# A change to a kernel

A Trainium2 kernel in raw Bass. Each change is traced through the code before it is run; then its result is given, and at the end why.

## The inputs

From the reference program:

~~~python
D_MODEL = 1024
BATCH = 1
SEQ = 1024
DEPTH = 1
HEAD_DIM = 64
ATTN_HEADS = 8
ATTN_W = ATTN_HEADS * HEAD_DIM
CONV_W = 256
MEM_HEADS = 4
MEM_W = MEM_HEADS * HEAD_DIM
MIX_W = ATTN_W + CONV_W + MEM_W
N_MEM = 256
DILATED_PATTERNS = ((128, 1), (512, 4), (2048, 16))
ROPE_THETA = 500000.0
ROT_DIM = HEAD_DIM // 4
CONV_K = 31
FFN_CONV_K = 3
D_FF = 2816
IN_COLS = 3 * ATTN_W + 2 * CONV_W + MEM_W
SPLITS = (ATTN_W, 2 * ATTN_W, 3 * ATTN_W, 3 * ATTN_W + 2 * CONV_W)
NORM_EPS = 1e-6
NEG_INF = -1e30
GRID_W = 64
CTX_LEN = 256
ROPE_THETA_2 = 10000.0
F32 = jnp.float32
A_HEADS = 4
A_QK = HEAD_DIM
A_V = 2 * HEAD_DIM
A_QBLOCK = 128
B_HEADS = 4
B_DK = HEAD_DIM // 2
B_DV = HEAD_DIM
B_GATE_RANK = 16
B_GATE_TAU = 16.0
B_CHUNK = 64
C_HEADS = 4
C_DH = HEAD_DIM
NA_ROWS = 8
NA_COLS = 16
A_WIDTH = A_HEADS * A_V
B_WIDTH = B_HEADS * B_DV
C_WIDTH = C_HEADS * C_DH
MIX_WIDTH = A_WIDTH + B_WIDTH + C_WIDTH
IN_WIDTH = sum(IN_SIZES)
N_GROUPS = 4
EXPERTS_PER_GROUP = 8
TOP_K = 2
def setup_inputs(seed=0):
    out = dict(first_inputs(seed))
    for name, value in second_inputs(seed + 1).items():
        if name != "x":
            out[name + "_2"] = value
    return out
def setup_inputs(seed=0):
    import zlib
    import numpy as np
    out = dict(_drawn_inputs(seed))
    spreads = {}
    factors = {'mix_norm_g': 5.757,
     'mem_norm_g': 8.0,
     'q_norm_g': 8.0,
     'k_norm_g': 8.0,
     'mq_norm_g': 8.0,
     'mk_norm_g': 8.0,
     'conv_dw_b': 4.134,
     'conv_ln_g': 5.199,
     'conv_ln_b': 6.263,
     'ffn_norm_g': 3.53,
     'ffn_dw_b': 3.458,
     'b_mod_2': 2.802,
     'norm1_g_2': 8.0,
     'norm2_g_2': 5.651,
     'diff_lambda_2': 4.728,
     'diff_sub_g_2': 43.133,
     'gla_w_decay_2': 3.892,
     'gla_b_decay_2': 8.0,
     'gla_norm_g_2': 8.0,
     'na_rel_bias_2': 64.0,
     'b_router_group_2': 8.0,
     'b_router_expert_2': 27.761,
     'final_g_2': 8.823}
    for name, (base, spread) in spreads.items():
        noise = np.random.default_rng([zlib.crc32(name.encode()), seed]).standard_normal(out[name].shape)
        drawn = base * np.exp(spread * noise) if base else spread * noise
        out[name] = jnp.asarray(drawn.astype(out[name].dtype))
    for name, factor in factors.items():
        out[name] = (out[name] * factor).astype(out[name].dtype)
    return out
~~~

## The kernel

This version passes the check below. Parts that the changes do not touch are left out, as marked.

~~~python
from contextlib import ExitStack
import numpy as np
import concourse.bass as bass
from concourse import mybir
F32 = mybir.dt.float32
I32 = mybir.dt.int32
U32 = mybir.dt.uint32
U8 = mybir.dt.uint8
ACT = mybir.ActivationFunctionType
ALU = mybir.AluOpType
AX = mybir.AxisListType
P = 128
T = 1024
D = 1024
KD = D // P
NMEM = 256
NCTX = 256
FF = 2816
KF = FF // P
# ... lines 20 to 25 stand in the diff
class Phase:
    def __init__(self, nc, tag):
        self.nc, self.tag, self.ctx, self.sems = nc, tag, ExitStack(), []
    def __enter__(self):
        return self
    def __exit__(self, *e):
        self.nc.clear_and_free_semaphores(self.sems)
        self.nc.all_engine_barrier(sem_only=True)
        return self.ctx.__exit__(*e)
    def sb(self, name, shape, dt=F32):
        return self.ctx.enter_context(self.nc.sbuf_tensor(f"{self.tag}_{name}", shape, dt))
    def ps(self, name, shape, dt=F32):
        return self.ctx.enter_context(self.nc.psum_tensor(f"{self.tag}_{name}", shape, dt))
    def sem(self, name):
        self.sems.append(self.nc.alloc_semaphore(f"{self.tag}_{name}"))
        return self.sems[-1]
class Steps:
    def __init__(self, eng, sem):
        self.eng, self.sem, self.n, self.i, self.k = eng, sem, 0, None, 0
# ... lines 45 to 63 left out
class Weights:
    def __init__(self, nc, sb, tag, w_dram, K, count, first=0):
# ... lines 66 to 68 left out
        self.ready = [nc.alloc_semaphore(f"{tag}_w_ready{u}") for u in range(self.R)]
# ... lines 70 to 81 left out
        for dst, src, sem in self.copies:
            sp.dma_start(dst, src).then_inc(sem, 16)
def attention(nc, tag, cst, pairs, q, keys, v, KT, diff=None, scratch=None, ahead=None):
# ... lines 85 to 102 left out
    with Phase(nc, tag) as ph:
# ... lines 104 to 122 left out
        s_ready, max_ready, p_ready, d_ready = (ph.sem(s) for s in ("s_ready", "max_ready", "p_ready", "d_ready"))
        t_ready, t_free, o_ready, o_free, step = (ph.sem(s) for s in ("t_ready", "t_free", "o_ready", "o_free", "step"))
        half_done = ph.sem("half_done") if packed else None
        with nc.Block() as block:
# ... lines 127 to 131 left out
            def _(pe):
# ... lines 133 to 150 left out
                def turn(i, which):
                    for g in which:
                        group, j = groups[g], i * ng + g
                        if g == 0 or (diff is None and group[0][0] != groups[g - 1][0][0]):
                            pe.wait_ge(d_ready, i + 1)
# ... lines 156 to 161 left out
                def values(j, part=0, of=1):
                    m = j // 2
                    if part == 0:
                        pe.wait_ge(t_free, (4 * j + 4) * ng)
                        if j >= PO:
                            pe.wait_ge(o_free, j - PO + 1)
                    o = o_banks[j % PO]
                    for x in range(seen):
                        if not part * seen < (x + 1) * of <= (part + 1) * seen:
                            continue
                        for u in range(heads):
                            M = P // heads
                            mm = nc.tensor.matmul(o[M * u:M * u + M, :], v[:, x, m * P + M * u:m * P + M * u + M],
                                                  probT[j % PT][:, u, x, :], start=(x == 0), stop=(x == seen - 1))
                    if part == of - 1:
                        mm.then_inc(o_ready, 1)
# ... lines 178 to 256 left out
def dilated_attention(nc, din, cst, pairs, q, k, v, y_dram, y_filled):
# ... lines 258 to 262 left out
    with Phase(nc, "a1") as ph:
# ... lines 264 to 281 left out
        with nc.Block() as block:
# ... lines 283 to 295 left out
            def _(pe):
# ... lines 297 to 325 left out
                def values(j, part=0, of=1):
                    m, half = j // 2, j % 2
                    if part == 0:
                        pe.wait_ge(t_free, 8 * j + 8)
                        if j == 0:
                            pe.wait_ge(vc_in, 16 * 16)
                        if j >= 2:
                            pe.wait_ge(o_free, j - 1)
                    for y, (kind, a, b) in enumerate(parts):
                        if not part * len(parts) <= y * of < (part + 1) * len(parts):
                            continue
                        for u in range(2):
                            mine = probT[:, j % PT, u].rearrange("p t n -> p (t n)").rearrange("p (x n) -> p x n", n=P)
                            o = o_ps[64 * u:64 * u + 64, j % 2, :]
                            f = slice(m * P + 64 * u, m * P + 64 * u + 64)
                            if kind == "class":
                                lhsT, rhs = vc[:, a, b, f], mine[:, 2 + b:16:4, 32 * a:32 * a + 32]
                                o = o.rearrange("p (t n) -> p t n", t=4)[:, :, 32 * a:32 * a + 32]
                            else:
                                first, end = max(4 * a - 3, 0), min(4 * a + 1, 14)
                                lhsT, rhs = v[:, (4 * half + a) % tiles, f], mine[:, first:end:3, :]
                                o = o[:, max(a - 1, 0) * P:min(a + 1, 4) * P]
                            mm = nc.tensor.matmul(o, lhsT, rhs, start=(y == 0), stop=(y == len(parts) - 1))
                    if part == of - 1:
                        mm.then_inc(o_ready, 1)
# ... lines 351 to 430 left out
def near_attention(nc, din, cst, q, k, kx, v2, vn, bias, bias_in, scratch, ahead, other, other_den, gain):
# ... lines 432 to 439 left out
    with Phase(nc, "an") as ph:
# ... lines 441 to 455 left out
        with nc.Block() as block:
# ... lines 457 to 474 left out
            def _(pe):
# ... lines 476 to 504 left out
                def values(j, part=0, of=1):
                    m, R = j // 2, j % 2
                    if part == 0:
                        pe.wait_ge(t_free, 12 * j + 12)
                        if j == 0:
                            pe.wait_ge(vn_in, 16 * 16)
                        if j >= 1:
                            pe.wait_ge(o_free, j)
                    for y, (kind, a, b) in enumerate(parts):
                        if not part * len(parts) <= y * of < (part + 1) * len(parts):
                            continue
                        for u in range(2):
                            o, f = o_ps[64 * u:64 * u + 64, :], slice(m * P + 64 * u, m * P + 64 * u + 64)
                            if kind == "ctx":
                                lhsT, rhs = v[:, TT + b, f], probT[:, j % PT, u, :, a * P:(a + 1) * P]
                            else:
                                lhsT = vn[:, 4 * (a // 2) + R + b, 256 * (a % 2) + f.start:256 * (a % 2) + f.stop]
                                rhs = probT[:, j % PT, u, a, b * P:(b + 1) * P]
                                o = o[:, a * P:(a + 1) * P]
                            mm = nc.tensor.matmul(o, lhsT, rhs, start=(y == 0), stop=(y == len(parts) - 1))
                    if part == of - 1:
                        mm.then_inc(o_ready, 1)
# ... lines 527 to 659 left out
def front(nc, din, cst, pack, vec, vecs, n, proj, conv, km, v, vm, big20, spare):
# ... lines 661 to 673 left out
    with Phase(nc, tag) as ph:
# ... lines 675 to 697 left out
        acc = ph.ps("acc", [P, 2, T])
# ... lines 699 to 707 left out
        product_done, copied, added, weights_added, tokens_added = (ph.sem(x) for x in (
# ... lines 709 to 748 left out
        with nc.Block() as block:
# ... lines 750 to 809 left out
            def _(pe):
# ... lines 811 to 857 left out
                def rows(j):
                    kind, t = tiles[j]
# ... lines 860 to 968 left out
            def _(act):
# ... lines 970 to 994 left out
                def keep_rows(j):
                    kind, t = tiles[j]
# ... lines 997 to 1082 left out
            def _(dve):
                st = Steps(dve, step)
                V = nc.vector
                def keep(j):
                    kind, c = tiles[j]
# ... lines 1088 to 1170 left out
                B11, B12, B21, B22 = b11, b12, b21, b22
                t1, t2, t3, t4 = (token_sums_of[x] for x in ("t1", "t2", "t3", "t4"))
                def weight_sum(p, name):
                    a11, a12, a21, a22, s1 = (quarter(p, x) for x in ("a11", "a12", "a21", "a22", "s1"))
# ... lines 1175 to 1193 left out
                def assemble(p, step_):
# ... lines 1195 to 1198 left out
                    def add(out, old, kind):
                        dve.wait_ge(product_done, before + KINDS.index(kind) + 1)
                        V.tensor_tensor(out, old, bank(before + KINDS.index(kind)), ALU.add).then_inc(added, 1)
# ... lines 1202 to 1274 left out
                V.tensor_tensor(t1, B12, B11, ALU.subtract).then_inc(tokens_added, 1)
                dve.wait_ge(tokens_added, 1)
                V.tensor_tensor(t2, B22, t1, ALU.subtract).then_inc(tokens_added, 1)
                V.tensor_tensor(t3, B22, B12, ALU.subtract).then_inc(tokens_added, 1)
# ... lines 1279 to 1318 left out
                dve.sem_inc(S_free, 1)
# ... lines 1320 to 1324 left out
                for c in range(2):
                    V.scalar_tensor_tensor(out=conv[:, c, :], in0=conv[:, c, :], scalar=vecs["ln_g"][:, c:c + 1],
                                           in1=ssum[:], op0=ALU.mult, op1=ALU.mult).then_inc(ln_done, 1)
                norm("m", 1)
                invert("km")
# ... lines 1330 to 1336 stand in the diff
    items = [("po", j) for j in range(n_po)] + [("f", 0, 0), ("tok",), ("f", 0, 1), ("rstd",)]
    pos = {x: p for p, x in enumerate(items)}
    by_act = [x[0] in ("tok", "rstd") for x in items]
    with Phase(nc, tag) as ph:
        low = V[:, KF * P:KF * P + 4 * T].rearrange("p (k t) -> p k t", k=4)
# ... lines 1342 to 1347 left out
        wp, wp_ready = po.w, po.ready
        ph.sems += wp_ready
        flat = wp[:].rearrange("p r k n -> p (r k n)")
        mixed = [hidden[:, 4:8, :], hidden[:, 12:16, :]]
        po_B = [[x[:, :, y * BANK:(y + 1) * BANK] for y in range(2)] for x in mixed]
        po_T = [hidden[:, x:x + 2, :].rearrange("p a (b n) -> p (a b) n", b=2) for x in (8, 10, 16, 18)]
        po_S = [[hidden[:, 2 * x + y // 2, y % 2 * BANK:(y % 2 + 1) * BANK].rearrange("p (k n) -> p k n", k=4) for y in range(4)]
                for x in range(2)]
        po_P = [hidden[:, 20, x * BANK:(x + 1) * BANK] for x in range(2)]
        po_U = [hidden[:, 21, x * BANK:(x + 1) * BANK] for x in range(2)]
        first_half, last_half = slice(0, BANK), slice(BANK, T)
# ... lines 1359 to 1366 stand in the diff
        end = KF * P + 4 * T
        wsum = [[V[:, a * BANK:(a + 1) * BANK] for a in range(4)],
                [low[:, 2, BANK:2 * BANK], V[:, 4 * BANK:5 * BANK], low[:, 3, BANK:2 * BANK], V[:, end:end + BANK]]]
        wsum = [[x.rearrange("p (k n) -> p k n", k=4) for x in row] for row in wsum]
        up_ready = [ph.sem("up_ready0"), ph.sem("up_ready1")]
        done, dve_kept, act_kept, scaled, squared, sum_added, tok_ready, tok_inverted, rstd_ready, step = (ph.sem(s) for s in (
            "done", "dve_kept", "act_kept", "scaled", "squared", "sum_added", "tok_ready", "tok_inverted", "rstd_ready", "step"))
        middle, conved, silu_done, hid_done = (ph.sem(s) for s in ("middle", "conved", "silu_done", "hid_done"))
# ... lines 1375 to 1384 left out
        def product_done(i, j):
            return 2 + 7 * (i - 1) + j + 1
# ... lines 1387 to 1395 left out
        def wait_product_kept(eng, i, j):
            if j == 0:
                eng.wait_ge(p1_kept, i)
            else:
                eng.wait_ge(product_kept, 6 * (i - 1) + j)
        with nc.Block() as block:
            @block.sync
            def _(sp):
                def load_up(i):
                    if i == 1:
                        sp.wait_ge(sum_added, KD)
                    if i >= 2:
                        sp.wait_ge(hid_done, i - 1)
# ... lines 1409 to 1412 left out
                    sp.dma_start(wp[:, j % 4], din["w_out"][j].rearrange("p (k n) -> p k n", k=KD)).then_inc(wp_ready[j % 4], 16)
                for k in range(KD):
                    sp.wait_ge(dve_kept, k + 1)
# ... lines 1416 to 1424 stand in the diff
            def _(pe):
                def begin(x):
# ... lines 1427 to 1477 left out
                for i in range(1, n_up):
# ... lines 1479 to 1482 left out
                    for j, (wj, bj) in enumerate(products):
                        q = 7 * (i - 1) + j
                        if q >= 8:
                            wait_product_kept(pe, *divmod(q - 8 + 7, 7))
# ... lines 1487 to 1490 left out
                            if i == 1:
                                pe.wait_ge(tsum_ready, 1)
# ... lines 1493 to 1498 stand in the diff
                    act.wait_ge(po_done, 7 * m + 1)
                    nc.scalar.activation(po_P[m % 2], po_bank(m, 0), ACT.Copy).then_inc(po_first, 1)
# ... lines 1501 to 1514 left out
                for i in range(n_up):
                    taps = up[:, i % 2, W:W + 8]
                    if i:
                        act.wait_ge(done, product_done(i, 0))
# ... lines 1519 to 1521 left out
                    for s in range(2):
                        if i:
                            act.wait_ge(raw_ready, 2 * (i - 1) + s + 1)
                        else:
                            wait_kept(act, pos["f", i, s])
                        if i:
                            act.wait_ge(hid_done, i)
# ... lines 1529 to 1534 left out
            def _(dve):
                st = Steps(dve, step)
                V_ = nc.vector
                def add_square(k):
                    dve.wait_ge(squared, k + 1)
                    if k == 0:
                        dve.sem_inc(sum_added, 1)
# ... lines 1542 to 1558 left out
                dve.wait_ge(x_back, 16)
                u, v = po_U
                for m in range(n_po // 2):
# ... lines 1562 to 1581 left out
                    dve.sem_inc(dve_kept, 1)
                    V_.tensor_scalar(n[ca], h[:, ca, :], vecs["ffn_g"][:, ca:ca + 1], None, ALU.mult).then_inc(scaled, 1)
                    st.done(V_.tensor_tensor(h21, h21, v, ALU.add))
                    kept(V_.tensor_tensor(h21, h21, of(6), ALU.subtract), 7)
                    dve.sem_inc(dve_kept, 1)
                    V_.tensor_scalar(n[cb], h[:, cb, :], vecs["ffn_g"][:, cb:cb + 1], None, ALU.mult).then_inc(scaled, 1)
# ... lines 1588 to 1602 left out
                def weight_sums(i):
                    s1, s2, s3, s4 = wsum[i % 2]
                    dve.wait_ge(up_ready[i % 2], 16 * (i // 2 + 1))
                    if i > 2:
                        dve.wait_ge(done, product_done(i - 2, 6))
# ... lines 1608 to 1611 left out
                def assemble(i):
                    first, last = slice(0, BANK), slice(BANK, T)
                    def add(out, j, other, op=ALU.add):
                        dve.wait_ge(done, product_done(i, j))
# ... lines 1616 to 1632 left out
                for i in range(n_up):
# ... lines 1634 to 1636 left out
                    for s in range(2):
# ... lines 1638 to 1647 left out
                                                        scalar=taps[:, 4 * s + 2:4 * s + 3], in1=y[:, s, 0:T - 1],
                                                        op0=ALU.mult, op1=ALU.add))
                        if s == 0:
# ... lines 1651 to 1657 stand in the diff
    TR = TT + 2
    LOW = 7
    n_pair, n_mod = KD // 2, 6 * KD
    down = [(kind, m) for m in range(n_pair) for kind in ("a11", "s1", "s4", "a12")] + [("s2", m) for m in range(n_pair)]
    down += [("a22", 0)] + [("s3", m) for m in range(n_pair)] + [("a22", m) for m in range(1, n_pair)]
    at_down = {x: i for i, x in enumerate(down)}
    n_down = len(down)
# ... lines 1665 to 1674 left out
    pos = {x: p for p, x in enumerate(prods)}
    by_dve = [x[0] == "s" and x[2] > 0 for x in prods]
    first_r = pos["r", 0, 0]
    NR = 6
# ... lines 1679 to 1683 left out
    with Phase(nc, tag) as ph:
# ... lines 1685 to 1695 left out
        wd = [V[:, u * DQ:(u + 1) * DQ] for u in range(5)] + [flat[:, 2 * D:2 * D + DQ]]
        B11, B12, B21, B22 = (hidden[:, y * KH:(y + 1) * KH, x * BANK:(x + 1) * BANK] for y in range(2) for x in range(2))
# ... lines 1698 to 1703 left out
        spare = hidden[:, KF - 1, BANK:T]
        csum, cdiag = spare[:, 0:NCTX], spare[:, NCTX:2 * NCTX].rearrange("p (t n) -> p t n", t=2)
        wr = [x.rearrange("p r t -> p (r t)").rearrange("p (k n) -> p k n", k=KD) for x in (early[:], tail[:])]
# ... lines 1707 to 1719 stand in the diff
        q_ready = [ph.sem(f"q_ready{u}") for u in range(4)]
        r_ready = [[ph.sem(f"r_ready{c}_{k}") for k in range(KD)] for c in range(2)]
        h_stored = ph.sem("h_stored")
# ... lines 1723 to 1737 left out
        def wait_tile(eng, c):
            if c in (8, 9):
                wait_kept(eng, pos["h", c, 0])
# ... lines 1741 to 1749 stand in the diff
            return 2 + m % 2, m // 2 + 1
        def loaded(eng, slot, nth):
            eng.wait_ge(d_ready[slot], 16 * nth)
        with nc.Block() as block:
            @block.sync
            def _(sp):
                def load_down(slot, tile, half):
                    sp.dma_start(wd[slot], din["w_down"][tile][:, half * DQ:(half + 1) * DQ]).then_inc(d_ready[slot], 16)
                def after(kind, m):
                    sp.wait_ge(down_done, at_down[kind, m] + 1)
# ... lines 1760 to 1762 left out
                def swap(y):
                    c = turned[y]
                    wait_tile(sp, c)
                    if y >= 2:
                        sp.wait_ge(swap_free, y - 1)
# ... lines 1768 to 1774 stand in the diff
                load_down(3, 2, 1)
                for m in range(n_pair):
                    after("s1", m)
                    sp.wait_ge(s14_ready, 2 * m + 2)
                    if m + 1 < n_pair:
                        load_down(1, 2 * m + 3, 1)
                    else:
                        load_down(1, 0, 0)
                    after("s4", m)
                    if m + 1 < n_pair:
                        load_down(4, 2 * m + 3, 0)
                    if m + 2 < n_pair:
                        load_down(a11_slot(m)[0], 2 * m + 4, 0)
# ... lines 1788 to 1832 left out
                sp.wait_ge(down_done, n_down)
                sp.dma_start(nctx, din["ctx"]).then_inc(ctx_in, 16)
                sp.wait_ge(prod_done, pos["h", 9, 0] + 1)
# ... lines 1836 to 1859 left out
            def _(pe):
                def begin(x):
                    p = pos[x]
                    if p >= NR:
                        wait_kept(pe, p - NR)
                    else:
                        pe.wait_ge(added, n_down + p - NR + 1)
                    return bank(x)
                def token_sums(x):
# ... lines 1869 to 1871 left out
                    for t in range(4):
                        mm = nc.tensor.matmul(X[:, x, t:t + 1], ssum[:, (4 * x + t) * P:(4 * x + t + 1) * P], cst["ones"][:, 0:1],
                                              start=True, stop=True)
                    mm.then_inc(tok_ready, 1)
                def spread_half(x):
                    pe.wait_ge(tok_inverted, 2 - x)
                    nc.tensor.matmul(X[:, x, :], cst["ones"], diag[:, 4 * x:4 * x + 4, :].rearrange("p t n -> p (t n)"),
                                     start=True, stop=True).then_inc(spread, 1)
                def down_product(kind, m, weights, src):
                    q = at_down[kind, m]
                    if q >= NR:
                        pe.wait_ge(added, q - NR + 1)
                    for k in range(KH):
# ... lines 1885 to 1911 stand in the diff
                loaded(pe, 2, 6)
                down_product("a22", 1, wd[2], B12)
                token_sums(1)
                loaded(pe, 4, 8)
                down_product("a22", 2, wd[4], B12)
                spread_half(1)
                loaded(pe, 0, 7)
                down_product("a22", 3, wd[0], B12)
# ... lines 1920 to 1994 left out
            def _(act):
                def square(e, x0, x1, tile, sem):
# ... lines 1997 to 1999 left out
                    act.dma_start(h_dram[:, tile, x0:x1], h[:, tile, x0:x1]).then_inc(sem, 16)
# ... lines 2001 to 2004 left out
                def shift(x):
                    for k in range(KD):
                        act.wait_ge(scaled, KD * (1 - x) + k + 1)
                        hx = h[:, k, x * BANK:(x + 1) * BANK]
                        nc.scalar.activation(hx, hx, ACT.Identity, bias=mod[:, k, 0:1]).then_inc(normed, 1)
                def keep_half(c, x):
                    act.wait_ge(prod_done, pos["h", c, x] + 1)
                    nc.scalar.activation(pr[:, c, x * BANK:(x + 1) * BANK], bank(("h", c, x)), ACT.Copy).then_inc(act_kept, 1)
                def keep_first(m):
                    act.wait_ge(prod_done, pos["s", m, 0] + 1)
                    nc.scalar.activation(pr[:, pairs[m][1], 0:BANK], bank(("s", m, 0)), ACT.Copy).then_inc(act_kept, 1)
                def keep_context(c):
                    act.wait_ge(prod_done, pos["c", c] + 1)
                    nc.scalar.activation(pc[:, c, :], bank(("c", c))[:, 0:NCTX], ACT.Copy).then_inc(act_kept, 1)
# ... lines 2019 to 2026 left out
                for u, (m, a) in enumerate(units):
                    act.wait_ge(multiplied, u + 1)
                    nc.scalar.activation(prod[:, u % 2, :], prod[:, u % 2, :], ACT.Copy,
                                         accum_out=mod[:, m:m + 1, a]).then_inc(summed, 1)
                    if (m, a + 1) not in units and m + 4 < n_mod:
                        act.dma_start(thin_w[m % 4], din["w_mod"][m + 4]).then_inc(thin_in[m % 4], 16)
                    if u == 8:
                        act.wait_ge(lam_sum, 1)
                        nc.scalar.activation(lam[:], X[:, 0, 0:2], ACT.Exp).then_inc(lam_exp, 1)
                for m in range(n_pair):
                    act.wait_ge(added, at_down["s2", m] + 1)
                    square(m, 0, T, 2 * m, h_stored)
                act.wait_ge(added, at_down["s3", 0] + 1)
                square(4, 0, T, 1, h_stored)
                for x in (1, 0):
                    for m in range(1, n_pair):
                        act.wait_ge(added, at_down["s3" if x else "a22", m] + 1)
# ... lines 2044 to 2054 left out
                nc.scalar.activation(ctok[:], X[:, 0, 0:2], ACT.Sqrt, bias=cst["eps"], scale=1.0 / D).then_inc(tok_root, 1)
# ... lines 2056 to 2081 left out
            def _(dve):
# ... lines 2083 to 2092 left out
                def sums_1_4(m):
                    a11, a12 = a11_slot(m), a12_slot(m)
                    loaded(dve, 4, m + 1)
                    loaded(dve, 1, m + 1)
                    V_.tensor_tensor(wd[1], wd[4], wd[1], ALU.add).then_inc(s14_ready, 1)
# ... lines 2098 to 2101 left out
                    V_.tensor_tensor(wd[4], wd[a12[0]], wd[4], ALU.subtract).then_inc(s14_ready, 1)
                def sum_2(m):
# ... lines 2104 to 2108 left out
                    V_.tensor_tensor(wd[w21], wd[w21], wd[w11], ALU.subtract).then_inc(s2_ready, 1)
                def sum_3(m):
# ... lines 2111 to 2113 left out
                    V_.tensor_tensor(wd[w11], wd[w11], wd[w21], ALU.subtract).then_inc(s3_ready, 1)
                def add(kind, m):
                    q = at_down[kind, m]
                    dve.wait_ge(down_done, q + 1)
# ... lines 2118 to 2132 left out
                def normalize(x):
# ... lines 2134 to 2140 left out
                    for k in range(KD):
# ... lines 2142 to 2146 left out
                        V_.scalar_tensor_tensor(out=hx, in0=hx, scalar=a1[:, k:k + 1], in1=X[:, x, :], op0=ALU.mult,
                                                op1=ALU.mult).then_inc(scaled, 1)
                l = vecs["lam"]
# ... lines 2150 to 2156 stand in the diff
                for m in range(n_pair):
                    thin(16 * m, 4)
                    add("a11", m)
# ... lines 2160 to 2164 left out
                    if m == n_pair - 1:
                        dve.wait_ge(down_done, at_down["s4", m] + 1)
                        V_.tensor_tensor(B22, B22, B12, ALU.subtract).then_inc(turned_b, 1)
                    add("s4", m)
                    thin(16 * m + 12, 4)
                    if m + 1 < n_pair:
# ... lines 2171 to 2177 stand in the diff
                sum_2(2)
                add("s2", 1)
                sum_2(3)
                add("s2", 2)
# ... lines 2182 to 2188 stand in the diff
                add_square(2)
                sum_3(2)
                add("a22", 0)
# ... lines 2192 to 2195 left out
                for a in range(2):
                    st.done(V_.tensor_tensor(mod[:, 0:2 * KD, a], mod[:, 0:2 * KD, a], vecs["b_mod"][:, 0:2 * KD], ALU.add))
                for o, a in ((a1, 0), (ac, 1)):
                    V_.scalar_tensor_tensor(out=o, in0=mod[:, KD:2 * KD, a], scalar=1.0, in1=vecs["g1"], op0=ALU.add,
# ... lines 2200 to 2231 left out
                def weight_sums(m):
# ... lines 2233 to 2236 left out
                    if m >= 2:
                        dve.wait_ge(prod_done, pos["s", m - 2, 5] + 1)
# ... lines 2239 to 2242 left out
                def assemble(m):
# ... lines 2244 to 2248 left out
                    def of(j):
                        dve.wait_ge(prod_done, pos["s", m, j] + 1)
                        return bank(("s", m, j))
                    wait_kept(dve, pos["s", m, 0])
# ... lines 2253 to 2261 left out
                def turn(y):
# ... lines 2263 to 2267 left out
                    dve.sem_inc(swap_free, 1)
                weight_sums(0)
                dve.wait_ge(c_squared, 1)
                V_.tensor_reduce(csum, csq.rearrange("p (k t) -> p t k", k=KD), AX.X, ALU.add).then_inc(c_summed, 1)
# ... lines 2272 to 2302 left out
def gla_and_out(nc, tag, cst, vecs, din, h, h_dram, gate2, others, w, dec_in, wb, xb, pr, pc, rows, V):
# ... lines 2304 to 2312 left out
    with Phase(nc, tag) as ph:
# ... lines 2314 to 2319 left out
        wd = pc[:, 3, :].rearrange("p (d n) -> p d n", d=2)
# ... lines 2321 to 2326 left out
        ps = ph.ps("ps", [P, 8, BANK])
        z_ps = ps[:, 0:6, :].rearrange("p a n -> p (a n)").rearrange("p (d n) -> p d n", d=2)
        ring = [ps[:, 2 * x:2 * x + 2, :] for x in range(2)]
# ... lines 2330 to 2339 left out
        z_ready, read, log_ready, step, own = (ph.sem(s) for s in ("z_ready", "read", "log_ready", "step", "own"))
# ... lines 2341 to 2356 left out
        with nc.Block() as block:
# ... lines 2358 to 2376 left out
            def _(pe):
# ... lines 2378 to 2390 left out
                def unit(n, u):
# ... lines 2392 to 2398 left out
                    X, Y = (q, k) if n == 0 else (pairs[n % 3][:, 0, :], pairs[n % 3][:, 1, :])
# ... lines 2400 to 2550 left out
            def _(dve):
# ... lines 2552 to 2567 left out
                def arguments(n):
# ... lines 2569 to 2572 left out
                    X, Y = (pairs[n % 3][:, x, :].rearrange(half, h=2, m=m) for x in range(2))
# ... lines 2574 to 2683 left out
def route(nc, tag, cst, vecs, din, h, mixed, wb, big, V, mod, a2, r, h2_dram, wu, u_ready, xb, x_ready):
    def m(j):
        return mod[:, j * KD:(j + 1) * KD, 0]
    NR = 7
    n = KD
    with Phase(nc, tag) as ph:
# ... lines 2690 to 2714 left out
        acc = ph.ps("acc", [P, 2, T])
# ... lines 2716 to 2724 left out
        done, half_done, added, squared, sum_added, logits_ready, logits_kept, logits_turned, summed, rooted, rstd_ready = (ph.sem(s) for s in (
            "done", "half_done", "added", "squared", "sum_added", "logits_ready", "logits_kept", "logits_turned", "summed", "rooted", "rstd_ready"))
# ... lines 2727 to 2818 left out
                nc.tensor.matmul(pre_ps, cst["before"], both.rearrange("p t e -> p (t e)"), start=True, stop=False)
# ... lines 2820 to 3010 left out
def experts(nc, tag, cst, din, r, ids, h2_dram, y_dram, y_filled, wu, u_ready, xb, x_ready, y_rows, f, got, y, hid, a2, shift):
    H = 512
    KH = H // P
    PARTS = 2
    with Phase(nc, tag) as ph:
        ph.sems += u_ready + x_ready
        wd = ph.sb("wd", [P, 2, KH, D])
# ... lines 3018 to 3025 left out
        d_ready = [ph.sem("d_ready0"), ph.sem("d_ready1")]
# ... lines 3027 to 3034 left out
        with nc.Block() as block:
            @block.sync
            def _(sp):
# ... lines 3038 to 3044 left out
                def load_down(i, u, block):
                    e = expert_of(sp, r, block)
                    sp.wait_ge(y_done, i * 2 + (u + 1))
                    sp.dma_start(wd[:, u].rearrange("p k n -> p (k n)"), din["w_edown"][bass.ds(e, 1)].rearrange(
                        "a p n -> (a p) n")).then_inc(d_ready[u], 16)
# ... lines 3050 to 3328 left out
def second_block(nc, din, cst, vecs, h, mod, neg_lam, sub_g, pr, pc, v2, vr, o2_first):
    with ExitStack() as ctx:
            def sb(name, shape, dt=F32):
                return ctx.enter_context(nc.sbuf_tensor(name, shape, dt))
            diff_den = sb("diff_den", [P, 4 * TT, 2])
            bias = ctx.enter_context(nc.sbuf_tensor("near_bias", [P, 2, 2, 5 * P], F32))
            bias_in = [ctx.enter_context(nc.semaphore(f"near_in{b}")) for b in range(2)]
# ... lines 3336 to 3341 left out
def experts_block(nc, din, cst, vecs, h, h_dram, mod, a2, big, pc, vr, V, w_o2, dec_in, y_dram, y_filled, out, stack):
    with ExitStack() as outer:
        def keep(name, shape, dt=F32):
            return outer.enter_context(nc.sbuf_tensor(name, shape, dt))
# ... lines 3346 to 3354 left out
        u_ready = [nc.alloc_semaphore(f"{half}_ready{u}") for half in ("gate", "up") for u in range(2)]
        x_ready = [nc.alloc_semaphore("x_ready0"), nc.alloc_semaphore("x_ready1")]
        f = big[:, 0:16, :].rearrange("p (t a) n -> p t a n", a=2)
        got = [nc.alloc_semaphore(f"got{t}") for t in range(TT)]
        with nc.sbuf_tensor("wb", [P, KD, 2 * P], F32) as wb:
# ... lines 3360 to 3372 left out
    before = np.triu(np.ones((P, P)), 1).astype(f)
# ... lines 3374 to 3399 left out
def program(nc, din, out, upto=99):
    small, tables = constants()
    with ExitStack() as ctx:
        def sb(name, shape, dt=F32):
            return ctx.enter_context(nc.sbuf_tensor(name, shape, dt))
        width = sum(a.shape[1] for a in small.values())
        pack = sb("pack", [P, width])
        cst, o = {}, 0
# ... lines 3408 to 3411 left out
        vecs, o = {}, 0
        for name, n in VECS:
            vecs[name] = vec[:, o:o + n]
            o += n
        h = sb("h", [P, KD, T])
# ... lines 3417 to 3423 stand in the diff
        with ExitStack() as stack:
            def inner(name, shape, dt=F32):
                return stack.enter_context(nc.sbuf_tensor(name, shape, dt))
            big = inner("big", [P, KF, T])
            proj, conv = big[:, 0:14, :], big[:, 14:16, :]
            v = big[:, 16:20, :].rearrange("p a n -> p (a n)").rearrange("p (t n) -> p t n", t=TT)
            km = big[:, 20, 0:512].rearrange("p (a n) -> p a n", a=2)
            vm = big[:, 20, 512:1024].rearrange("p (a n) -> p a n", a=2)
            front(nc, din, cst, pack, vec, vecs, h, proj, conv, km, v, vm, big[:, 20, :], big[:, 21, :])
# ... lines 3433 to 3436 left out
            with ExitStack() as short:
                w_po = Weights(nc, lambda name, shape: short.enter_context(nc.sbuf_tensor(name, shape, F32)), "po",
# ... lines 3439 to 3445 stand in the diff
            pr = big[:, 0:17, :]
            pc = flat[:, 17 * T:19 * T].rearrange("p (a n) -> p a n", a=8)
# ... lines 3448 to 3454 stand in the diff
            w_o2_ready = [nc.alloc_semaphore(f"o2_w_ready{u}") for u in range(4)]
            dec_in = nc.alloc_semaphore("dec_in")
            w_dec = flat[:, 17 * T + 6 * P:18 * T].rearrange("p (d n) -> p d n", d=2)
            o2_first = Loads([(w_dec, din["w_dec"], dec_in)] + [(w_o2[u], din["w_out2a"][u].rearrange("p (k n) -> p k n", n=P), w_o2_ready[u]) for u in range(2)])
            second_block(nc, din, cst, vecs, h, mod, neg_lam, sub_g[:], pr, pc, v2, vr, o2_first)
            experts_block(nc, din, cst, vecs, h, h_dram, mod, a2[:], big, pc, vr, V, (w_o2, w_o2_ready), dec_in, y_dram, y_filled, out, stack)
# ... lines 3461 to 3464 left out
def lay_out(x):
# ... lines 3466 to 3474 left out
    v = {"mix_g": col(x["mix_norm_g"][0]), "mem_g": col(x["mem_norm_g"][0]), "ffn_g": col(x["ffn_norm_g"][0]),
         "q_g": np.stack([np.tile(x[g][0], 2) for g, m in (("q_norm_g", 4), ("k_norm_g", 4), ("mq_norm_g", 2))
                          for _ in range(m)], axis=1),
         "mk_g": np.stack([np.tile(x["mk_norm_g"][0], 2)] * 2, axis=1),
# ... lines 3479 to 3494 left out
def more(x, d, v, tables, col, wtiles, wrows):
# ... lines 3496 to 3541 left out
    v.update({"g1": col(x["norm1_g_2"][0]),
              "g2": col(x["norm2_g_2"][0]), "b_mod": col(x["b_mod_2"][0]), "lam": lam,
              "sub_g": np.stack([x["diff_sub_g_2"][0]] * 4, axis=1),
              "gla_g": np.stack([np.tile(x["gla_norm_g_2"][0], 2)] * 2, axis=1),
# ... lines 3546 to 3552 left out
    din = {k: nc.dram_tensor(f"in_{k}", a.shape, mybir.dt.from_np(a.dtype), kind="ExternalInput").ap()
           for k, a in arrays.items()}
# ... lines 3555 to 3559 left out
~~~

## The check

Each version is built for the chip and then run in the instruction-level simulator with its race detector on. The run must end, and the outputs must be finite and agree with the reference within bounds. A version can fail by a data race, a semaphore race, a deadlock, NaN or inf, wrong values, a read of memory that it has not written, or a refusal by the build. The simulator fills memory that was never written with NaN and refuses most reads of bytes that still belong to an earlier tile.

## Change 1, to the kernel above

~~~diff
--- before.py
+++ after.py
@@ -20,6 +20,7 @@
 KH = KF // 2
 DQ = KH * P
 BANK = 512
+FIRST_DOWN = 3
 EPS = 1e-6
 NEG = -1e30
 SCALE = 64.0 ** -0.5
@@ -1330,7 +1331,7 @@
                 rope(1)
                 norm("km", 0)
                 norm("km", 1)
-def mid(nc, din, vecs, cst, h, hidden, po, V, w_down, down_ready, x_back, h_dram, h_back):
+def mid(nc, din, vecs, cst, h, hidden, po, V, w_down, down_ready, x_back, h_dram, h_back, ffn_ps):
     tag = "fm"
     W = KD * 2 * P
     n_po, n_up = KD, KF
@@ -1359,8 +1360,8 @@
         raw = flat[:, 0:2 * T].rearrange("p (s t) -> p s t", s=2)
         y = flat[:, 2 * T:4 * T].rearrange("p (s t) -> p s t", s=2)
         diag = flat[:, 0:T].rearrange("p (t n) -> p t n", t=TT)
-        ring = ph.ps("ring", [P, 4, T])
-        banks = ring[:].rearrange("p r (a n) -> p (r a) n", a=2)
+        banks = ffn_ps[:]
+        ring = banks.rearrange("p (r a) n -> p r (a n)", a=2)
         B = [[x[:, :, y * BANK:(y + 1) * BANK] for y in range(2)] for x in (low, high[:])]
         tsum = [h[:, 2 * a:2 * a + 2, :].rearrange("p a (b n) -> p (a b) n", b=2) for a in range(4)]
         p1, u2 = (low[:, k, BANK:2 * BANK] for k in range(2))
@@ -1416,9 +1417,12 @@
                     sp.dma_start(h_dram[:, k, :], h[:, k, :]).then_inc(h_stored, 16)
                 for i in range(1, n_up):
                     load_up(i)
+                sp.wait_ge(done, product_done(n_up - 2, 6))
+                sp.dma_start(w_down[:, 0:DQ], din["w_down"][0][:, 0:DQ]).then_inc(down_ready[0], 16)
                 sp.wait_ge(done, product_done(n_up - 1, 2))
-                sp.dma_start(w_down[:, 0:DQ], din["w_down"][0][:, 0:DQ]).then_inc(down_ready[0], 16)
                 sp.dma_start(w_down[:, DQ:2 * DQ], din["w_down"][1][:, DQ:2 * DQ]).then_inc(down_ready[1], 16)
+                sp.wait_ge(done, product_done(n_up - 1, 5))
+                sp.dma_start(V[:, 4 * DQ:5 * DQ], din["w_down"][1][:, 0:DQ]).then_inc(down_ready[4], 16)
                 sp.wait_ge(done, product_done(n_up - 1, 6))
                 sp.dma_start(h[:], h_dram).then_inc(h_back, 16)
             @block.tensor
@@ -1493,6 +1497,14 @@
                         for k in range(4):
                             mm = nc.tensor.matmul(bank(i, j), wj[:, k, :], bj[:, k, :], start=(k == 0), stop=(k == 3))
                         mm.then_inc(done, 1)
+                q = 7 * (n_up - 1)
+                assert q % 8 == FIRST_DOWN
+                wait_product_kept(pe, *divmod(q - 8 + 7, 7))
+                pe.wait_ge(down_ready[0], 16)
+                pe.wait_ge(hid_done, KH)
+                for k in range(KH):
+                    nc.tensor.matmul(banks[:, FIRST_DOWN, :], w_down[:, k * P:(k + 1) * P], hidden[:, k, 0:BANK], start=(k == 0),
+                                     stop=(k == KH - 1))
             @block.scalar
             def _(act):
                 def keep_first(m):
@@ -1651,7 +1663,10 @@
                             dve.sem_inc(conved, 1)
                     dve.wait_ge(silu_done, i + 1)
                     V_.tensor_tensor(hidden[:, i, :], y[:, 0, :], y[:, 1, :], ALU.mult).then_inc(hid_done, 1)
-def down_and_in(nc, din, vecs, cst, h, hidden, V, down_ready, mod, gains, lam_out, pr, pc, v2, vr, h_dram, h_back):
+                    if i >= KH:
+                        k = i - KH
+                        V_.tensor_tensor(hidden[:, k, last_half], hidden[:, k, last_half], hidden[:, k, first_half], ALU.subtract)
+def down_and_in(nc, din, vecs, cst, h, hidden, V, down_ready, mod, gains, lam_out, pr, pc, v2, vr, h_dram, h_back, ffn_ps):
     tag = "dn"
     a1, ac, a2, shc = gains
     neg_lam, sub_g = lam_out
@@ -1707,13 +1722,11 @@
         cos, sin = c_rows[:, 0, :], c_rows[:, 1, :]
         partner = sq
         nctx = vr[:, 0:TT, :].rearrange("p t n -> p (t n)").rearrange("p (k t) -> p k t", k=KD)
-        acc = ph.ps("acc", [P, 2, 3 * BANK])
-        banks = acc[:].rearrange("p s (a n) -> p (s a) n", a=3)
-        X = ph.ps("X", [P, 2, BANK])
+        banks, X = ffn_ps[:, 0:NR, :], ffn_ps[:, NR:, :]
         c_in, trig_in, ctx_in = (ph.sem(s) for s in ("c_in", "trig_in", "ctx_in"))
         thin_in = [ph.sem(f"thin_in{g}") for g in range(4)]
-        d_ready = down_ready + [ph.sem(f"d_ready{u}") for u in range(2, 6)]
-        ph.sems += down_ready
+        d_ready = [down_ready[u] if u in down_ready else ph.sem(f"d_ready{u}") for u in range(6)]
+        ph.sems += down_ready.values()
         down_done, added, turned_b, s14_ready, s2_ready, s3_ready = (ph.sem(s) for s in (
             "down_done", "added", "turned_b", "s14_ready", "s2_ready", "s3_ready"))
         lam_prod, lam_sum, lam_exp = (ph.sem(s) for s in ("lam_prod", "lam_sum", "lam_exp"))
@@ -1741,9 +1754,9 @@
             else:
                 wait_kept(eng, pos["s", next(m for m, pair in enumerate(pairs) if c in pair), 6])
         def bank(x):
-            return banks[:, (n_down + pos[x]) % NR, :]
+            return banks[:, (n_down + pos[x] + FIRST_DOWN) % NR, :]
         def down_bank(kind, m):
-            return banks[:, at_down[kind, m] % NR, :]
+            return banks[:, (at_down[kind, m] + FIRST_DOWN) % NR, :]
         def a11_slot(m):
             return (0, 5)[m % 2], m // 2 + 1
         def a12_slot(m):
@@ -1768,7 +1781,6 @@
                     for b in range(0, P, 32):
                         sp.dma_start(partner[b:b + 16, y % 2, :], pr[b + 16:b + 32, c, :]).then_inc(swapped[y % 2], 16)
                         sp.dma_start(partner[b + 16:b + 32, y % 2, :], pr[b:b + 16, c, :]).then_inc(swapped[y % 2], 16)
-                load_down(4, 1, 0)
                 load_down(2, 0, 1)
                 sp.dma_start(c_rows.rearrange("p a n -> p (a n)"), din["c"].partition_broadcast(P)).then_inc(c_in, 16)
                 load_down(5, 2, 0)
@@ -1885,27 +1897,28 @@
                         mm = nc.tensor.matmul(down_bank(kind, m), weights[:, k * P:(k + 1) * P], src[:, k, :], start=(k == 0),
                                               stop=(k == KH - 1))
                     mm.then_inc(down_done, 1)
+                pe.sem_inc(down_done, 1)
                 for m in range(n_pair):
-                    loaded(pe, *a11_slot(m))
-                    down_product("a11", m, wd[a11_slot(m)[0]], B11)
-                    if m == 0:
+                    if m:
+                        loaded(pe, *a11_slot(m))
+                        down_product("a11", m, wd[a11_slot(m)[0]], B11)
+                    else:
                         pe.wait_ge(lam_prod, 1)
                         nc.tensor.matmul(X[:, 0, 0:2], cst["ones"], lam[:], start=True, stop=True).then_inc(lam_sum, 1)
-                        pe.wait_ge(turned_b, 1)
                     pe.wait_ge(s14_ready, 2 * m + 1)
                     down_product("s1", m, wd[1], B12)
                     pe.wait_ge(s14_ready, 2 * m + 2)
                     down_product("s4", m, wd[4], B22)
                     loaded(pe, *a12_slot(m))
                     down_product("a12", m, wd[a12_slot(m)[0]], B21)
-                pe.wait_ge(turned_b, 2)
+                pe.wait_ge(turned_b, 1)
                 for m in range(n_pair):
                     pe.wait_ge(s2_ready, m + 1)
                     down_product("s2", m, wd[(0, 5)[m % 2]], B22)
-                pe.wait_ge(turned_b, 3)
+                pe.wait_ge(turned_b, 2)
                 loaded(pe, 2, 5)
                 down_product("a22", 0, wd[2], B12)
-                pe.wait_ge(turned_b, 4)
+                pe.wait_ge(turned_b, 3)
                 for m in range(n_pair):
                     pe.wait_ge(s3_ready, m + 1)
                     down_product("s3", m, wd[(1, 4, 5, 1)[m]], B22)
@@ -2150,7 +2163,6 @@
                 V_.tensor_tensor(lam[:, 0:1], l[:, 0:1], l[:, 1:2], ALU.mult)
                 V_.tensor_tensor(lam[:, 1:2], l[:, 2:3], l[:, 3:4], ALU.mult).then_inc(lam_prod, 1)
                 V_.tensor_scalar(sub_g, vecs["sub_g"], 0.8, None, ALU.mult)
-                V_.tensor_tensor(B12, B12, B11, ALU.subtract).then_inc(turned_b, 1)
                 sums_1_4(0)
                 dve.wait_ge(h_back, 16)
                 dve.wait_ge(c_done, 1)
@@ -2171,7 +2183,7 @@
                         sums_1_4(m + 1)
                     add("a12", m)
                 sum_2(1)
-                dve.wait_ge(turned_b, 2)
+                dve.wait_ge(turned_b, 1)
                 V_.tensor_tensor(B12, B22, B21, ALU.subtract).then_inc(turned_b, 1)
                 add("s2", 0)
                 dve.sem_inc(sum_added, 1)
@@ -2182,7 +2194,7 @@
                 add_square(1)
                 sum_3(0)
                 sum_3(1)
-                dve.wait_ge(turned_b, 3)
+                dve.wait_ge(turned_b, 2)
                 dve.wait_ge(down_done, at_down["s2", 3] + 1)
                 V_.tensor_tensor(B22, B22, B11, ALU.subtract).then_inc(turned_b, 1)
                 add("s2", 3)
@@ -3417,7 +3429,7 @@
         y_dram = nc.dram_tensor("y_dram", (NB * BR, T), F32).ap()
         h_dram = nc.dram_tensor("h_dram", (P, KD, T), F32).ap()
         y_filled, x_back, h_back = (nc.alloc_semaphore(x) for x in ("y_filled", "x_back", "h_back"))
-        down_ready = [nc.alloc_semaphore("down_ready0"), nc.alloc_semaphore("down_ready1")]
+        down_ready = {u: nc.alloc_semaphore(f"down_ready{u}") for u in (0, 1, 4)}
         mod = sb("mod", [P, 6 * KD, 2])
         neg_lam, sub_g = sb("neg_lam", [P, 1]), sb("sub_g", [P, 4])
         a1, ac, a2, shc = (sb(x, [P, KD]) for x in ("a1", "ac", "a2", "shc"))
@@ -3439,7 +3451,9 @@
                                din["w_out"], KD, KD)
                 x_again = Loads([(h[:], din["x"], x_back)], w_po)
                 attention(nc, "am", cst, 2, proj[:, 12:14, :], [(km, NMEM)], vm, NMEM // P, ahead=x_again)
-                mid(nc, din, vecs, cst, h, big, w_po, V, V[:, 0:KF * P], down_ready, x_back, h_dram, h_back)
+                held = stack.enter_context(ExitStack())
+                ffn_ps = held.enter_context(nc.psum_tensor("ffn_ps", [P, 8, BANK], F32))
+                mid(nc, din, vecs, cst, h, big, w_po, V, V[:, 0:KF * P], down_ready, x_back, h_dram, h_back, ffn_ps)
             if upto == 2:
                 return
             flat = big[:].rearrange("p a n -> p (a n)")
@@ -3448,7 +3462,8 @@
             vr = flat[:, 19 * T:19 * T + (TT + 2) * 256].rearrange("p (t n) -> p t n", n=256)
             v2 = V[:].rearrange("p (t n) -> p t n", n=768)
             down_and_in(nc, din, vecs, cst, h, big, V, down_ready, mod, (a1[:], ac[:], a2[:], shc[:]), (neg_lam[:], sub_g[:]), pr, pc,
-                        v2, vr, h_dram, h_back)
+                        v2, vr, h_dram, h_back, ffn_ps)
+            held.close()
             if upto == 3:
                 return
             w_o2 = [flat[:, 17 * T:17 * T + 6 * P].rearrange("p (k n) -> p k n", n=P), h[:, KD - 1, T - 6 * P:T].rearrange("p (k n) -> p k n", n=P)]
~~~

### Trace

1. Hunks in order.
   - `FIRST_DOWN = 3` is new.
   - `mid` takes `ffn_ps`; `banks` is its 8 banks and `ring` a regrouped view.
   - SP in `mid`: the slot 0 load moves up to product (20, 6), slot 1 stays at (21, 2), and a new slot 4 load follows (21, 5).
   - PE in `mid`: 11 matmuls into bank 3, with no increment.
   - DVE in `mid`: an in-place subtract on `hidden[:, k, last_half]`.
   - `down_and_in`: `banks` and `X` come from `ffn_ps`, `d_ready` from a dictionary, and the bank indices shift by 3.
   - `load_down(4, 1, 0)` and the first `turned_b` operation go; `pe.sem_inc(down_done, 1)` replaces product `("a11", 0)`; the `turned_b` waits drop by one.
   - `program`: three semaphores, and `ffn_ps` held over both phases.

2. PSUM space and shape. [P, 8, 512] fp32 is 8 banks of 2 KiB, all of PSUM. It is entered after `attention` returns, whose phase has closed, and `held.close()` comes before the next phase. Both old sets of tensors also totalled 8 banks (4×T; 6 + 2). `"p (r a) n -> p r (a n)"` with a=2 merges adjacent contiguous dims. `NR` is 6, so `X` is banks 6 and 7. Uses of `ring` or `acc` in omitted lines cannot be checked.

3. Is bank 3 free for the early product? `q = 7 * 21 = 147` and 147 % 8 = 3, so the assert holds. The previous user at distance 8 is q=139, and `divmod(146, 7)` = (20, 6), whose own q is 7·19+6 = 139. The wait is `product_kept >= 6 * 19 + 6` = 120, exactly that product's copy-out. Products 140 to 146 take banks 4,5,6,7,0,1,2 if the omitted `bank(i, j)` is q % 8, as the printed wait distance suggests. No later `mid` product comes back to bank 3.

4. Operands of the early product. The weights wait is `pe.wait_ge(down_ready[0], 16)`, one full DMA completion. The right side is `hidden[:, k, 0:BANK]` for k=0..10, covered by `hid_done >= 11`. The old product used `wd[0]` = V[0:1408] and B11 = hidden rows 0..10, first half; these are the same bytes. Start at k=0 and stop at k=10 match. The concurrent DVE subtract writes only columns 512..1023 and merely reads the first half.

5. Slot 0 load: who still uses V[0:1408]? `wsum[0]` is V[0:2048], used for even i, last i=20. `product_done(20, 6)` is the last product of that i, so all its readers are done. For i=21 the sums are low[2] last half, V[2048:2560], low[3] last half and V[6912:7424]. None lies in 0..1408. Slot 1, V[1408:2816], covers V[2048:2560] and keeps its old wait.

6. Slot 4 load: V[5632:7040]. `low` starts at 2816, so row 2 is 4864..5888 and row 3 is 5888..6912. The load crosses the end of s1 (5376..5888), row 3's first half (part of B[0][0]), s3 (6400..6912) and the start of s4 (6912..7424). `p1` and `u2`, at 3328..3840 and 4352..4864, are outside. Would product 6 of i=21 read any of these? SP waits for product 5 only. The `products` list is in omitted lines. If product 6 takes an unsummed weight from `up` with a right side in `h` or `high`, the load is safe; if it takes s1, s3, s4 or B[0][0], it races. The following wait for product 6 before `sp.dma_start(h[:], h_dram)` shows that `h` sums must survive that late, which fits the safe reading but does not prove it. This remains open.

7. The DVE subtract. i=11 gives k=0, i=16 gives k=5, i=21 gives k=10: each row once, last half minus first half, which is the removed `B12 - B11`. Is row k's write visible? At i=21, row 10 was written ten trips earlier. ACT's `act.wait_ge(hid_done, i)` followed by DVE's `silu_done, i + 1` orders rows below i, so k=i-11 is covered. The in-place operands align exactly, and the row is not a target of a later trip.

8. Completion across phases. The early matmuls carry no increment, and `pe.sem_inc` comes from the sequencer, which by the Trainium skill's PSUM page does not prove that earlier engine work is complete. Does something else order them? Between them stand the end of `nc.Block()` and the phase exit. The passing code clears `hid_done` there, although the last DVE `then_inc(hid_done, 1)` has no printed waiter in `mid`; such a clear needs the engine's work finished first. That points to the block's end completing engine work, after which `add("a11", 0)` and SP's slot reload see a finished product. The block's implementation is not printed, so this is an inference, the second open risk.

9. Counts of `down_done`. The `sem_inc` gives 1 before any product of the loop; s1 gives 2, s4 gives 3, a12 gives 4, so `at_down[...] + 1` holds, ending at 28. The bank for q is (q+3) % 6: q=0 gets 3, s1 gets 4, s4 gets 5, a12 gets 0, and q=6 returns to 3 after `added >= 1`. Projection p=0 uses (28+3) % 6 = 1, and its wait is added >= 23, i.e. q=22, bank 25 % 6 = 1. These agree. Banks 6 and 7 are never touched by the ring.

10. `turned_b`. Increments now: B22-B12 (1), B12=B22-B21 (2), B22-B11 (3). PE waits 1 before s2, 2 before a22, 3 before s3. DVE waits 1 and 2 before its dependent writes. The removed first wait guarded s1's B12; its last writer is now in `mid`, and DVE's later `s14_ready` increment, which PE awaits before s1, comes from the same FIFO engine.

11. Slot semaphores. Slot 4's first load still counts 16, so `loaded(dve, 4, 1)` passes, and slot 4's next reload still follows `after("s4", 0)`. Slot 0's second fill gives 32 for `a11_slot(2)` = (0, 2). Keys 0, 1 and 4 reuse the outer semaphores, the rest are new; `list += dict.values()` is legal. They are freed only at the end of `down_and_in`, after all their waits.

12. Hang check. SP reaches the slot 0 load after `load_up(21)`, which needs hid_done 20; DVE gets there without the early product. PE then needs only that load, hid_done 11 and kept 120. No cycle forms.

13. Weighing. Bank, slot and semaphore arithmetic all close. The riskiest new accesses are the slot 4 load after product 5 and the unsignalled matmuls; the latter rest on the block's end between the matmuls and `pe.sem_inc(down_done, 1)`. Nothing printed shows a fault, so a pass is forecast, with a data race as the leading alternative.

Verdict before the run: it passes the check (chance of passing: 77 in 100).

### Result

The version passed the check.

## Why change 1 passed

A near version read memory that it had not written, or went out of bounds:

~~~text
RuntimeError: Attempt to read data for psum tensor dn_acc (id: 10) accessed memory that's potentially conflicting with
  - fm_ring (line 39, 
~~~

From that version to this one (the hunks that bear on the fault; 2 others are left out):

~~~diff
--- before.py
+++ after.py
@@ -1361,6 +1361,6 @@
         y = flat[:, 2 * T:4 * T].rearrange("p (s t) -> p s t", s=2)
         diag = flat[:, 0:T].rearrange("p (t n) -> p t n", t=TT)
-        ring = ph.ps("ring", [P, 4, T])
-        banks = ring[:].rearrange("p r (a n) -> p (r a) n", a=2)
+        banks = ffn_ps[:]
+        ring = banks.rearrange("p (r a) n -> p r (a n)", a=2)
         B = [[x[:, :, y * BANK:(y + 1) * BANK] for y in range(2)] for x in (low, high[:])]
         tsum = [h[:, 2 * a:2 * a + 2, :].rearrange("p a (b n) -> p (a b) n", b=2) for a in range(4)]
@@ -1723,7 +1723,5 @@
         partner = sq
         nctx = vr[:, 0:TT, :].rearrange("p t n -> p (t n)").rearrange("p (k t) -> p k t", k=KD)
-        acc = ph.ps("acc", [P, 2, 3 * BANK])
-        banks = acc[:].rearrange("p s (a n) -> p (s a) n", a=3)
-        X = ph.ps("X", [P, 2, BANK])
+        banks, X = ffn_ps[:, 0:NR, :], ffn_ps[:, NR:, :]
         c_in, trig_in, ctx_in = (ph.sem(s) for s in ("c_in", "trig_in", "ctx_in"))
         thin_in = [ph.sem(f"thin_in{g}") for g in range(4)]
@@ -3454,5 +3452,7 @@
                 x_again = Loads([(h[:], din["x"], x_back)], w_po)
                 attention(nc, "am", cst, 2, proj[:, 12:14, :], [(km, NMEM)], vm, NMEM // P, ahead=x_again)
-                mid(nc, din, vecs, cst, h, big, w_po, V, V[:, 0:KF * P], down_ready, x_back, h_dram, h_back)
+                held = stack.enter_context(ExitStack())
+                ffn_ps = held.enter_context(nc.psum_tensor("ffn_ps", [P, 8, BANK], F32))
+                mid(nc, din, vecs, cst, h, big, w_po, V, V[:, 0:KF * P], down_ready, x_back, h_dram, h_back, ffn_ps)
             if upto == 2:
                 return
@@ -3463,5 +3463,6 @@
             v2 = V[:].rearrange("p (t n) -> p t n", n=768)
             down_and_in(nc, din, vecs, cst, h, big, V, down_ready, mod, (a1[:], ac[:], a2[:], shc[:]), (neg_lam[:], sub_g[:]), pr, pc,
-                        v2, vr, h_dram, h_back)
+                        v2, vr, h_dram, h_back, ffn_ps)
+            held.close()
             if upto == 3:
                 return
~~~

The easiest place to break is the product started in `mid` and read in the next phase. PE writes `banks[:, FIRST_DOWN, :]`. PE then replaces product `("a11", 0)` with `pe.sem_inc(down_done, 1)`, and `add("a11", 0)` reads bank (0 + 3) % 6 = 3.

In the near version those bytes were written under `ph.ps("ring", [P, 4, T])` and read under `ph.ps("acc", [P, 2, 3 * BANK])`. The message reports a read of `dn_acc` conflicting with `fm_ring`. The consumer is likely DVE's `add("a11", 0)`, since the message does not name the instruction.

The deciding rule comes from the check and the message: the simulator refuses most reads, through a later tensor, of bytes that still belong to an earlier one. Here `nc.psum_tensor("ffn_ps", [P, 8, BANK], F32)` is entered through `held`, which hangs on `stack` and not on `short` or a `Phase`. Both phases take views of it, and `held.close()` comes only after `down_and_in`.

Bank reuse also holds. q = 147 falls in bank 3, and the wait for 120 kept products covers q = 139. The PSUM page warns that a sequencer increment does not show that a matmul has completed. Completion therefore rests on the end of `nc.Block()`, whose code is not printed, or on the clear and barrier calls in the printed `Phase.__exit__`, whose implementations are not printed. The simulator raised nothing there; on a chip this is not run.

The trace in hindsight. The forecast was right. Steps 2, 3 and 9 carry it: one tensor spans both phases, bank 3 is free, and q = 0 reads bank 3. Step 2 treats the shared tensor mainly as a matter of space and never says that separate tensors would make the read illegal.

Step 7 is false in "ten trips earlier": row 10 is written at i = 10 and read at i = 21, which is eleven trips.

Step 6 rested on the unprinted `products` list, step 8 on the unprinted end of the block, and step 3 on an unprinted `bank(i, j)`. The pass, with the race detector on, settles the doubts of steps 6 and 8 for the simulator only.

To carry over. When a PSUM result is produced in one phase and read in the next, check that writer and reader use one tensor whose scope encloses both, then check the bank index and what completes the write before a bare `sem_inc` announces it.
